# Reordered opening of the first sublayer: modulation sums, norm statistics, weight loads and first FFN tiles across the queues

A Trainium2 kernel in raw Bass, reviewed for correctness before it was run.

## The reference

~~~python
import jax, jax.numpy as jnp
from jax import lax
import numpy as np
D_MODEL = 1024
BATCH = 1
SEQ = 128
DEPTH = 2
DEC_BATCH = 1
DEC_SEQ = 256
PAST_LEN = 128
GRID_W = 64
N_HEADS = 8
N_KV_HEADS = 2
HEAD_DIM = 64
GQA_GROUP = N_HEADS // N_KV_HEADS
AXIS_ROPE_DIM = HEAD_DIM // 2
ROPE_THETA = 10000.0
Q_BLOCK = 128
ATT_Q = N_HEADS * HEAD_DIM
ATT_KV = N_KV_HEADS * HEAD_DIM
CONV_CH = 512
CONV_K = 31
FOURIER_GROUPS = 4
FOURIER_GROUP_CH = 128
FOURIER_CH = FOURIER_GROUPS * FOURIER_GROUP_CH
SGU_GROUPS = 4
SGU_GROUP_CH = 128
SGU_CH = SGU_GROUPS * SGU_GROUP_CH
CHUNK = 128
FFN_DIM = 2816
N_SUBLAYERS = 3
N_MOD = 3 * N_SUBLAYERS
EVEN_IN = ATT_Q + 2 * ATT_KV + 2 * CONV_CH
EVEN_OUT = ATT_Q + CONV_CH
ODD_IN = FOURIER_CH + 2 * SGU_CH
ODD_OUT = FOURIER_CH + SGU_CH
N_EVEN = (DEPTH + 1) // 2
N_ODD = DEPTH // 2
RMS_EPS = 1e-6
LN_EPS = 1e-5
kernel_name = 'hybrid_diffusion_prefix_trunk_step'
def rms_norm(x, g):
    xf = x.astype(jnp.float32)
    y = xf * lax.rsqrt(jnp.mean(xf * xf, axis=-1, keepdims=True) + RMS_EPS)
    return (y * g.astype(jnp.float32)).astype(x.dtype)
def layer_norm(x, g, b):
    xf = x.astype(jnp.float32)
    mu = jnp.mean(xf, axis=-1, keepdims=True)
    xc = xf - mu
    var = jnp.mean(xc * xc, axis=-1, keepdims=True)
    return (xc * lax.rsqrt(var + LN_EPS) * g.astype(jnp.float32) + b.astype(jnp.float32)).astype(x.dtype)
def adaln(cond, w, b):
    return (jax.nn.silu(cond) @ w + b).reshape(cond.shape[0], N_MOD, D_MODEL)
def modulate(x, g, shift, scale):
    return rms_norm(x, g) * (1 + scale) + shift
def swiglu(h, w_in, w_out):
    gate, up = jnp.split(h @ w_in, 2, axis=-1)
    return (jax.nn.silu(gate) * up) @ w_out
def rope_tables(rows):
    t = jnp.arange(rows * GRID_W)
    row = (t // GRID_W).astype(jnp.float32)
    col = (t % GRID_W).astype(jnp.float32)
    inv_freq = 1.0 / (ROPE_THETA ** (jnp.arange(0, AXIS_ROPE_DIM, 2, dtype=jnp.float32) / AXIS_ROPE_DIM))
    ang = jnp.concatenate([row[:, None] * inv_freq, col[:, None] * inv_freq], axis=-1)
    return jnp.cos(ang), jnp.sin(ang)
def apply_rope(x, cos, sin):
    xf = x.astype(jnp.float32).reshape(*x.shape[:-1], HEAD_DIM // 2, 2)
    x0, x1 = xf[..., 0], xf[..., 1]
    cs = cos[None, :, None, :]
    sn = sin[None, :, None, :]
    out = jnp.stack([x0 * cs - x1 * sn, x0 * sn + x1 * cs], axis=-1)
    return out.reshape(x.shape).astype(x.dtype)
def block_attention(q, k, v):
    bsz, lq = q.shape[0], q.shape[1]
    nb = lq // Q_BLOCK
    qb = q.reshape(bsz, nb, Q_BLOCK, N_KV_HEADS, GQA_GROUP, HEAD_DIM).swapaxes(0, 1)
    scale = HEAD_DIM ** -0.5
    def one_block(qblk):
        s = jnp.einsum('bqkgd,bskd->bkgqs', qblk, k).astype(jnp.float32) * scale
        p = jax.nn.softmax(s, axis=-1).astype(v.dtype)
        return jnp.einsum('bkgqs,bskd->bqkgd', p, v)
    out = lax.map(one_block, qb)
    return out.swapaxes(0, 1).reshape(bsz, lq, ATT_Q)
def depthwise_conv(x, w, b):
    y = lax.conv_general_dilated(
        x, w[:, None, :], window_strides=(1,), padding=[(CONV_K // 2, CONV_K // 2)],
        dimension_numbers=('NWC', 'WIO', 'NWC'), feature_group_count=x.shape[-1])
    return y + b
def even_mixer(h, w_in, w_out, q_g, k_g, conv_w, conv_b, cn_g, cn_b, rope, ctx_kv):
    bsz, length, _ = h.shape
    q, k, v, a = jnp.split(h @ w_in, [ATT_Q, ATT_Q + ATT_KV, ATT_Q + 2 * ATT_KV], axis=-1)
    q = rms_norm(q.reshape(bsz, length, N_HEADS, HEAD_DIM), q_g)
    k = rms_norm(k.reshape(bsz, length, N_KV_HEADS, HEAD_DIM), k_g)
    v = v.reshape(bsz, length, N_KV_HEADS, HEAD_DIM)
    if ctx_kv is None:
        own_kv = (k, v)
        attn = block_attention(q, k, v)
    else:
        cos, sin = rope
        ck, cv = ctx_kv
        attn = block_attention(apply_rope(q, cos, sin),
                               jnp.concatenate([ck, apply_rope(k, cos, sin)], axis=1),
                               jnp.concatenate([cv, v], axis=1))
        own_kv = None
    glu = a[..., :CONV_CH] * jax.nn.sigmoid(a[..., CONV_CH:])
    conv = jax.nn.silu(layer_norm(depthwise_conv(glu, conv_w, conv_b), cn_g, cn_b))
    return jnp.concatenate([attn, conv], axis=-1) @ w_out, own_kv
def odd_mixer(h, w_in, w_out, sn_g, sn_b, w_s, b_s):
    bsz, length, _ = h.shape
    f, u, v = jnp.split(h @ w_in, [FOURIER_CH, FOURIER_CH + SGU_CH], axis=-1)
    f = f.reshape(bsz, length, FOURIER_GROUPS, FOURIER_GROUP_CH).astype(jnp.float32)
    four = jnp.fft.fft2(f, axes=(1, 3), norm='ortho').real.astype(h.dtype).reshape(bsz, length, FOURIER_CH)
    v = layer_norm(v, sn_g, sn_b).reshape(bsz, length // CHUNK, CHUNK, SGU_GROUPS, SGU_GROUP_CH)
    v = jnp.einsum('gpq,bnqgc->bnpgc', w_s, v) + jnp.swapaxes(b_s, 0, 1)[:, :, None]
    sgu = u * v.reshape(bsz, length, SGU_CH)
    return jnp.concatenate([four, sgu], axis=-1) @ w_out, None
def macaron_layer(x, mod, norm_g, ffn_in, ffn_out, mixer):
    m = mod[:, :, None, :]
    x = x + 0.5 * m[:, 2] * swiglu(modulate(x, norm_g[0], m[:, 0], m[:, 1]), ffn_in[0], ffn_out[0])
    mixed, own_kv = mixer(modulate(x, norm_g[1], m[:, 3], m[:, 4]))
    x = x + m[:, 5] * mixed
    x = x + 0.5 * m[:, 8] * swiglu(modulate(x, norm_g[2], m[:, 6], m[:, 7]), ffn_in[1], ffn_out[1])
    return x, own_kv
def run_stream(x, cond, rope, ctx_k, ctx_v, w_mod, b_mod, norm_g, ffn_w_in, ffn_w_out,
               ev_w_in, ev_w_out, q_norm_g, k_norm_g, conv_w, conv_b, conv_norm_g, conv_norm_b,
               od_w_in, od_w_out, sgu_norm_g, sgu_norm_b, sgu_w, sgu_b):
    ks, vs = [], []
    for layer in range(DEPTH):
        mod = adaln(cond, w_mod[layer], b_mod[layer])
        j = layer // 2
        if layer % 2 == 0:
            ctx_kv = None if ctx_k is None else (ctx_k[:, j], ctx_v[:, j])
            def mixer(h):
                return even_mixer(h, ev_w_in[j], ev_w_out[j], q_norm_g[j], k_norm_g[j], conv_w[j],
                                  conv_b[j], conv_norm_g[j], conv_norm_b[j], rope, ctx_kv)
        else:
            def mixer(h):
                return odd_mixer(h, od_w_in[j], od_w_out[j], sgu_norm_g[j], sgu_norm_b[j],
                                 sgu_w[j], sgu_b[j])
        x, own_kv = macaron_layer(x, mod, norm_g[layer], ffn_w_in[layer], ffn_w_out[layer], mixer)
        if own_kv is not None:
            ks.append(own_kv[0])
            vs.append(own_kv[1])
    return x, ks, vs
def setup_inputs(seed: int = 0) -> dict:
    key = jax.random.key(seed)
    ks = jax.random.split(key, 25)
    def nrm(k, shape, s):
        return jax.random.normal(k, shape, jnp.float32) * s
    return {
        'x_prompt': nrm(ks[0], (BATCH, SEQ, D_MODEL), 1.0),
        'x_sample': nrm(ks[1], (DEC_BATCH, DEC_SEQ, D_MODEL), 1.0),
        'cache_k': nrm(ks[2], (DEC_BATCH, N_EVEN, PAST_LEN, N_KV_HEADS, HEAD_DIM), 1.0),
        'cache_v': nrm(ks[3], (DEC_BATCH, N_EVEN, PAST_LEN, N_KV_HEADS, HEAD_DIM), 1.0),
        'c': nrm(ks[4], (DEC_BATCH, D_MODEL), 1.0),
        'c_ctx': nrm(ks[5], (D_MODEL,), 1.0),
        'w_mod': nrm(ks[6], (DEPTH, D_MODEL, N_MOD * D_MODEL), 0.3 * D_MODEL ** -0.5),
        'b_mod': nrm(ks[7], (DEPTH, N_MOD * D_MODEL), 0.01),
        'norm_g': 1.0 + nrm(ks[8], (DEPTH, N_SUBLAYERS, D_MODEL), 0.05),
        'ffn_w_in': nrm(ks[9], (DEPTH, 2, D_MODEL, 2 * FFN_DIM), D_MODEL ** -0.5),
        'ffn_w_out': nrm(ks[10], (DEPTH, 2, FFN_DIM, D_MODEL), FFN_DIM ** -0.5),
        'ev_w_in': nrm(ks[11], (N_EVEN, D_MODEL, EVEN_IN), D_MODEL ** -0.5),
        'ev_w_out': nrm(ks[12], (N_EVEN, EVEN_OUT, D_MODEL), EVEN_OUT ** -0.5),
        'q_norm_g': 1.0 + nrm(ks[13], (N_EVEN, HEAD_DIM), 0.05),
        'k_norm_g': 1.0 + nrm(ks[14], (N_EVEN, HEAD_DIM), 0.05),
        'conv_w': nrm(ks[15], (N_EVEN, CONV_K, CONV_CH), CONV_K ** -0.5),
        'conv_b': nrm(ks[16], (N_EVEN, CONV_CH), 0.01),
        'conv_norm_g': 1.0 + nrm(ks[17], (N_EVEN, CONV_CH), 0.05),
        'conv_norm_b': nrm(ks[18], (N_EVEN, CONV_CH), 0.01),
        'od_w_in': nrm(ks[19], (N_ODD, D_MODEL, ODD_IN), D_MODEL ** -0.5),
        'od_w_out': nrm(ks[20], (N_ODD, ODD_OUT, D_MODEL), ODD_OUT ** -0.5),
        'sgu_norm_g': 1.0 + nrm(ks[21], (N_ODD, SGU_CH), 0.05),
        'sgu_norm_b': nrm(ks[22], (N_ODD, SGU_CH), 0.01),
        'sgu_w': nrm(ks[23], (N_ODD, SGU_GROUPS, CHUNK, CHUNK), CHUNK ** -0.5),
        'sgu_b': 1.0 + nrm(ks[24], (N_ODD, SGU_GROUPS, CHUNK), 0.01),
    }
def reference(x_prompt, x_sample, cache_k, cache_v, c, c_ctx, w_mod, b_mod, norm_g, ffn_w_in,
              ffn_w_out, ev_w_in, ev_w_out, q_norm_g, k_norm_g, conv_w, conv_b, conv_norm_g,
              conv_norm_b, od_w_in, od_w_out, sgu_norm_g, sgu_norm_b, sgu_w, sgu_b):
    weights = (w_mod, b_mod, norm_g, ffn_w_in, ffn_w_out, ev_w_in, ev_w_out, q_norm_g, k_norm_g,
               conv_w, conv_b, conv_norm_g, conv_norm_b, od_w_in, od_w_out, sgu_norm_g,
               sgu_norm_b, sgu_w, sgu_b)
    y_prompt, ctx_ks, ctx_vs = run_stream(x_prompt, c_ctx[None, :], None, None, None, *weights)
    new_cache_k = jnp.stack(ctx_ks, axis=1)
    new_cache_v = jnp.stack(ctx_vs, axis=1)
    rows = x_sample.shape[1] // GRID_W
    rope = rope_tables(rows)
    y_sample, _, _ = run_stream(x_sample, c, rope, cache_k, cache_v, *weights)
    return (y_prompt, y_sample, new_cache_k, new_cache_v)
_drawn_inputs = setup_inputs
def setup_inputs(seed=0):
    import zlib
    import numpy as np
    out = dict(_drawn_inputs(seed))
    spreads = {}
    factors = {'cache_k': 8.0,
     'cache_v': 8.0,
     'b_mod': 3.836,
     'q_norm_g': 8.0,
     'conv_b': 8.0,
     'conv_norm_g': 8.0,
     'conv_norm_b': 8.0,
     'sgu_norm_g': 8.0,
     'sgu_norm_b': 8.0,
     'sgu_b': 8.0}
    for name, (base, spread) in spreads.items():
        noise = np.random.default_rng([zlib.crc32(name.encode()), seed]).standard_normal(out[name].shape)
        drawn = base * np.exp(spread * noise) if base else spread * noise
        out[name] = __import__('jax').numpy.asarray(drawn.astype(out[name].dtype))
    for name, factor in factors.items():
        out[name] = (out[name] * factor).astype(out[name].dtype)
    return out
~~~

## The kernel before

This version passed the check below.

Parts that the change does not touch are left out, as marked.

~~~python
from contextlib import ExitStack
import numpy as np
import concourse.bass as bass
import concourse.mybir as mybir
FP32 = mybir.dt.float32
F32R = mybir.dt.float32r
ALU = mybir.AluOpType
ACT = mybir.ActivationFunctionType
AX = mybir.AxisListType
P = 128
D_MODEL, CTX, LAT, PAST = 1024, 128, 256, 128
TOK = CTX + LAT
TT = TOK // P
SEGS = [(0, 0, CTX), (1, CTX, TOK)]
KT = D_MODEL // P
FFN = 2816
FT = FFN // P
HEADS, KV_HEADS, HD = 8, 2, 64
QT = HEADS * HD // P
GRID_W, THETA = 64, 10000.0
CONV_CH, CONV_K = 512, 31
CT = CONV_CH // P
PADW = CONV_K // 2
PAD_AT = [PADW, 2 * PADW + CTX]
PAD_N = 3 * PADW + TOK
CONV_N = PAD_N - (CONV_K - 1)
CONV_AT = [0, CTX + PADW]
N_MOD = 9
N_SUB = 6
MODT = N_MOD * KT
RMS_EPS, LN_EPS = 1e-6, 1e-5
EARLY_TAPS = 3
POOL_TILES, TAP_BUFS = [0, 3], 2
DVE_TILES = [1, 2]
RING = 4
MRING = 5
TRING = 6
STEP_TILES = [1, 2, 1, 2]
UNIT = 2048
HALF = UNIT // 2
FFN_OUT_UNITS = FT // 2
FFN_UNITS = FT + FFN_OUT_UNITS
# ... lines 43 to 45 left out
UNITS = sum(_sizes)
PAIR = 2 * P
PAIR_TILES = 2
LOOPS = (FT - 2) // RING
FIRST_TILES = KT * PAIR_TILES
MOD_TILES = 2 * MODT - FIRST_TILES
TILES_BEFORE = {0: 3, 2: 0, 3: 0, 5: 2}
TILE_LOOPS = {0: LOOPS, 2: LOOPS, 3: LOOPS, 5: 1}
TILES_OUT = {0: [2] * 7 + [1, 0, 0], 2: [1, 1] + [0] * 8, 3: [2] * 5 + [0] * 5, 5: [0] * 10}
# ... lines 55 to 59 left out
LAYER_PAIRS = MODT // PAIR_TILES
FFN_OF = {0: (0, 0), 2: (0, 1), 3: (1, 0), 5: (1, 1)}
COND_ROWS = 32
A_BMOD, A_NORM_G, A_ROWS = 0, MODT, MODT + N_SUB * KT
B_BMOD, B_CONV_B = 0, MODT
B_CN_G, B_CN_B, B_SN_G, B_SN_B = (B_CONV_B + CT * i for i in range(1, 5))
B_QG = B_CONV_B + 5 * CT
B_KG, B_ROWS = B_QG + 1, B_QG + 2
R_SWAP, R_COS, R_SIN, R_N = 0, P, P + LAT, P + 2 * LAT
F_CH, F_LAT, F_CTX, F_N = 0, 2 * P, 2 * P + 4 * LAT, 2 * P + 4 * LAT + 2 * P
def shape_constants():
# ... lines 71 to 75 left out
    freq = (1.0 / np.float32(THETA) ** (np.arange(0, half, 2, dtype=np.float32) / np.float32(half))).astype(np.float32)
    ang = np.concatenate([row[:, None] * freq, col[:, None] * freq], axis=-1)
    cos = np.repeat(np.cos(ang), 2, axis=1).T
    sin = np.repeat(np.sin(ang), 2, axis=1).T * np.tile([-1.0, 1.0], half)[:, None]
    rope = np.concatenate([swap, np.tile(cos, (2, 1)), np.tile(sin, (2, 1))], axis=1)
# ... lines 81 to 123 left out
def build(nc, cache_k, cache_v, c, c_ctx, sgu_w, sgu_b, k_ident, k_rope, k_fourier, w_units, w_pairs, w_rows,
          x_cols, cond_cols, cols_a, cols_b, conv_cols, y_cols, new_cache_k, new_cache_v):
    ctx = ExitStack()
    with ctx:
        def sb(name, shape, dt=FP32, stack=ctx):
            return stack.enter_context(nc.sbuf_tensor(name, shape, dt))
        def sem(name):
            return ctx.enter_context(nc.semaphore(name))
# ... lines 132 to 143 left out
        eps = sb("eps", [P, 1])
        vec_a = sb("vec_a", [P, A_ROWS])
        vec_b = sb("vec_b", [P, B_ROWS])
        conv_wt = sb("conv_wt", [P, CT, CONV_K])
# ... lines 148 to 150 left out
        mod_part = sb("mod_part", [P, 2, PAIR])
        scale_bias = sb("scale_bias", [P, KT])
        mod_cols = sb("mod_cols", [P, 2 * MODT, 2])
        m_shift = sb("m_shift", [P, N_SUB, KT, 2])
# ... lines 155 to 207 left out
        ps = ctx.enter_context(nc.psum_tensor("ps", [P, 8, 512], FP32))
# ... lines 209 to 221 left out
        const_in, cond_in = sem("const_in"), sem("cond_in")
        x_in = [sem(f"x_in{h}") for h in range(2)]
        vectors_in = sem("vectors_in")
        setup = sem("setup")
        pick_ready = sem("pick_ready")
        cond_ready = sem("cond_ready")
        x_ready = sem("x_ready")
        y_done = sem("y_done")
        half_ready = sem("half_ready")
        sq_done, stat_done, root_done, rms_done, bc_done = (
            sem(n) for n in ("sq_done", "stat_done", "root_done", "rms_done", "bc_done"))
        full_done, a_hi_done, a_ready = sem("full_done"), sem("a_hi_done"), sem("a_ready")
        dve_self = sem("dve_self")
        acc_done = sem("acc_done")
        silu_done, h_hi_done = sem("silu_done"), sem("h_hi_done")
# ... lines 237 to 248 left out
        tap_ready, tap_added = sem("tap_ready"), sem("tap_added")
        ln_mean_done, ln_xc, ln_sq, ln_stat, ln_ms, ln_root, ln_diag, ln_bc, ln_y = (
            sem(n) for n in ("ln_mean_done", "ln_xc", "ln_sq", "ln_stat", "ln_ms", "ln_root",
                             "ln_diag", "ln_bc", "ln_y"))
        ln_out = sem("ln_out")
        conv_summed, v_summed = sem("conv_summed"), sem("v_summed")
        ln_added = sem("ln_added")
        o_in, o_copied, o_t, o_tc, o_z_done, o_z_copied, o_sgu, o_bias, o_four = (
            sem(n) for n in ("o_in", "o_copied", "o_t", "o_tc", "o_z_done", "o_z_copied", "o_sgu", "o_bias",
                             "o_four"))
        block = ctx.enter_context(nc.Block())
        def slot(u):
            return u % RING
        def probs(m):
            return e_sig if m % 2 else prob
        def conv_sum():
            return rot[:].rearrange("p a b -> p (a b)")[:, 0:CONV_N]
        def mod_rows(b):
            return m_raw[:, b // 2, b % 2 * D_MODEL:(b % 2 + 1) * D_MODEL]
        def cond_row(cnd):
            return mod_rows(TRING + cnd)
        def row_products():
            return mod_rows(TRING + 2)
        def first_pair(k):
            return m_raw[:, k, :] if k < MRING else p_raw[:, k - MRING, :]
        @block.sync
        def _(sp):
            def load_unit(u, i=0):
                sp.wait_ge(unit_done, u + 1 + RING * i)
                sp.dma_start(w_raw[:, slot(u), :].unsqueeze(1),
                             w_units[bass.ds(u + i * RING, 1)].rearrange("u p n -> p u n")).then_inc(raw_in[slot(u)], 16)
            def load_pair(k):
                sp.dma_start(first_pair(k), w_pairs[k]).then_inc(pair_in[k], 16)
            def load_tile(n, i=0):
                sp.wait_ge(tile_used, n + 1 + sum(STEP_TILES) * i)
                sp.dma_start(mod_rows(n % TRING).unsqueeze(1),
                             w_rows[bass.ds(n + sum(STEP_TILES) * i, 1)].rearrange("t p n -> p t n")
                             ).then_inc(tile_in[n % TRING], 16)
            def load_ffn(s):
                u0, n = UNIT0[s], TILE0[s]
                if s == 0:
                    load_unit(u0)
                    load_pair(0)
                    load_pair(1)
                    load_unit(u0 + 1)
                    for k in range(2, KT):
                        load_pair(k)
                    load_unit(u0 + 2)
                    for dst, src in ((vec_b[:], cols_b), (conv_wt[:], conv_cols)):
                        sp.dma_start(dst, src).then_inc(vectors_in, 16)
                    sp.wait_ge(mod_used, MRING)
                    for cnd, src in enumerate((c_ctx.unsqueeze(0), c)):
                        sp.dma_start(cond_row(cnd), src.to_broadcast([P, D_MODEL])).then_inc(rows_in, 16)
                else:
                    load_unit(u0)
                    load_unit(u0 + 1)
                    load_unit(u0 + 2)
                for _ in range(TILES_BEFORE[s]):
                    load_tile(n)
                    n += 1
                done = 0
                for rounds, with_tiles in ((TILE_LOOPS[s], True), (LOOPS - TILE_LOOPS[s], False)):
                    if rounds:
                        with sp.Fori(0, rounds) as i:
                            for b in range(RING):
                                load_unit(u0 + 3 + RING * done + b, i)
                                if with_tiles:
                                    for t in range(STEP_TILES[b]):
                                        load_tile(n + sum(STEP_TILES[:b]) + t, i)
                        done += rounds
                n += sum(STEP_TILES) * TILE_LOOPS[s]
                for j, tiles in enumerate(TILES_OUT[s]):
                    load_unit(u0 + FT + 1 + j)
                    for _ in range(tiles):
                        load_tile(n)
                        n += 1
            sp.dma_start(cond_raw[:], cond_cols).then_inc(cond_in, 16)
            sp.dma_start(ident[:], k_ident).then_inc(const_in, 16)
            sp.dma_start(vec_a[:], cols_a).then_inc(vectors_in, 16)
            for h in range(2):
                half = slice(h * KT // 2, (h + 1) * KT // 2)
                sp.dma_start(x[:, half, :], x_cols[:, half, :]).then_inc(x_in[h], 16)
            load_ffn(0)
            u = UNIT0[1]
            for n in range(5):
                load_unit(u + n)
            sp.wait_ge(a_ready, 2 * KT)
# ... lines 336 to 354 left out
            for d in range(KT):
                sp.wait_ge(x_ready, KT * N_SUB + d + 1)
                sp.dma_start(y_cols[:, d, :], x[:, d, :]).then_inc(out_done, 16)
            sp.wait_ge(out_done, 16 * KT)
            sp.wait_ge(cache_out, 32)
        @block.gpsimd
        def _(pool):
# ... lines 362 to 365 left out
            def add_squares(n):
                for d in range(1, ADDED):
# ... lines 368 to 370 left out
                    first = n_sq[:, 0, :] if d == 1 else n_acc[:]
                    nc.gpsimd.tensor_tensor(n_acc[:], first, n_sq[:, d, :], ALU.add).then_inc(acc_done, 1)
            add_squares(1)
            pool.wait_ge(unit_done, RING + UNIT0[1])
# ... lines 375 to 381 left out
            for m, j in enumerate(POOL_TILES):
                acc = conv[:, j, :]
                for k in range(1, CONV_K):
                    n = m * (CONV_K - 1) + k - 1
                    pool.wait_ge(tap_ready, m * CONV_K + k + 1)
                    if n:
                        pool.wait_ge(tap_added, n)
                    nc.gpsimd.tensor_tensor(acc, acc, taps_buf[:, n % TAP_BUFS, :], ALU.add).then_inc(tap_added, 1)
            pool.wait_ge(tap_added, len(POOL_TILES) * (CONV_K - 1))
            def add_channel_squares(m, sq):
                for j in range(1, CT):
                    pool.wait_ge(ln_sq, CT * m + j + 1)
                    if m or j > 1:
                        pool.wait_ge(ln_added, (CT - 1) * m + j - 1)
                    nc.gpsimd.tensor_tensor(sq[:, 0, :], sq[:, 0, :], sq[:, j, :], ALU.add).then_inc(ln_added, 1)
            add_channel_squares(0, qk_sq)
            pool.wait_ge(ln_added, CT - 1)
# ... lines 399 to 401 left out
            for j in range(1, CT):
# ... lines 403 to 405 left out
                nc.gpsimd.tensor_tensor(o_vn[:, 0, 0:TOK], o_v[:, 0, :] if j == 1 else o_vn[:, 0, 0:TOK], o_v[:, j, :],
                                        ALU.add).then_inc(v_summed, 1)
            pool.wait_ge(v_summed, CT - 1)
            add_channel_squares(1, o_sq)
# ... lines 410 to 412 left out
        def _(act):
# ... lines 414 to 416 left out
            for i in range(2):
                nc.scalar.activation(cond[:, :, i:i + 1], cond_raw[:, i * KT:(i + 1) * KT].unsqueeze(2),
                                     ACT.Silu).then_inc(cond_ready, 1)
            def split(u, i=0):
                act.wait_ge(raw_in[slot(u)], 16 * (u // RING + 1) + 16 * i)
# ... lines 422 to 425 left out
            def norm_stats(n):
                preload(n, ACT.Sqrt)
                for d in range(KT):
# ... lines 429 to 432 left out
                    for lo, hi in pieces:
                        if lo or len(pieces) == 1:
                            act.wait_ge(x_ready, KT * n + d + 1)
                        ins = nc.scalar.activation(n_sq[:, d, lo:hi], x[:, d, lo:hi], ACT.Square)
                    ins.then_inc(sq_done, 1)
# ... lines 438 to 508 left out
            for n in range(2, 5):
# ... lines 510 to 512 left out
                for h in range(2):
                    m = 2 * (n - 2) + h
                    tile = (QT, None, 0, 1, 2, 3)[m]
                    dst = v_raw[:] if tile is None else qk[:, tile, :]
                    nc.scalar.activation(dst, ps[:, QKV_BANK[n] + h, 0:TOK], ACT.Copy).then_inc(qk_copied, 1)
                    if tile is not None:
                        act.wait_ge(qk_copied, m + 1)
                        nc.scalar.activation(qk_sq[:, tile, :], dst, ACT.Square).then_inc(qk_sq_done, 1)
# ... lines 521 to 648 left out
        def _(dve):
            self_n = [0]
            def mark(ins):
                ins.then_inc(dve_self, 1)
                self_n[0] += 1
                return self_n[0]
            def split(u, i=0):
                dve.wait_ge(hi_done, u + 1 + RING * i)
                nc.vector.tensor_tensor(w_lo[:, slot(u), :], w_raw[:, slot(u), :], w_hi[:, slot(u), :].bitcast(FP32),
                                        ALU.subtract).then_inc(lo_done, 1)
            def part_copy(k):
                dve.wait_ge(mod_used, k + 1)
                if k >= 2:
                    dve.wait_ge(cols_done, k - 1)
                nc.vector.tensor_copy(mod_part[:, k % 2, :], ps[:, SUM_BANK[k % 2], 0:PAIR]).then_inc(part_copied, 1)
            def first_modulation(k):
                dve.wait_ge(cols_done, k + 1)
                nc.vector.tensor_scalar(m_shift[:, 0, k, :], ps[:, 7, 0:2], vec_a[:, A_BMOD + k:A_BMOD + k + 1], None, ALU.add)
                nc.vector.tensor_scalar(m_scale[:, 0, k, :], ps[:, 7, 2:4], scale_bias[:, k:k + 1],
                                        vec_a[:, A_NORM_G + k:A_NORM_G + k + 1], ALU.add, ALU.mult).then_inc(first_mods, 1)
            def mod_tile(n, i=0):
                step = sum(STEP_TILES)
# ... lines 671 to 679 left out
            def bias(s, which):
                layer, m = s // 3, 3 * (s % 3) + which
                v, base = (vec_a, A_BMOD) if layer == 0 else (vec_b, B_BMOD)
                return v[:, base + m * KT:base + (m + 1) * KT].unsqueeze(2).to_broadcast([P, KT, 2])
            def raw_mod(s, which):
                t = (s // 3) * MODT + (3 * (s % 3) + which) * KT
                return mod_cols[:, t:t + KT, :]
            def modulation_in(s):
                mod_ready((3 * s + 2) * KT)
                mark(nc.vector.tensor_tensor(m_shift[:, s], raw_mod(s, 0), bias(s, 0), ALU.add))
                dve.wait_ge(dve_self, mark(nc.vector.tensor_tensor(m_scale[:, s], raw_mod(s, 1), bias(s, 1), ALU.add)))
                g = vec_a[:, A_NORM_G + s * KT:A_NORM_G + (s + 1) * KT].unsqueeze(2).to_broadcast([P, KT, 2])
                dve.wait_ge(dve_self, mark(nc.vector.scalar_tensor_tensor(
                    m_scale[:, s], m_scale[:, s], 1.0, g, ALU.add, ALU.mult)))
            def modulation_gate(s):
                mod_ready(3 * (s + 1) * KT)
                n = mark(nc.vector.tensor_tensor(m_gate[:, s], raw_mod(s, 2), bias(s, 2), ALU.add))
                dve.wait_ge(dve_self, n)
                if s % 3 != 1:
                    dve.wait_ge(dve_self, mark(nc.vector.tensor_scalar(m_gate[:, s], m_gate[:, s], 0.5, None, ALU.mult)))
            def residual(s, d):
                for cnd, lo, hi in SEGS:
                    ins = nc.vector.scalar_tensor_tensor(x[:, d, lo:hi], ps[:, d, lo:hi], m_gate[:, s, d, cnd:cnd + 1],
                                                         x[:, d, lo:hi], ALU.mult, ALU.add)
                    if d == KT - 1 and cnd == 0:
                        ins.then_inc(half_ready, 1)
                ins.then_inc(x_ready, 1)
            def inverse_rms(n):
                dve.wait_ge(root_done, n + 1)
# ... lines 709 to 715 left out
            def low(n, d):
                for cnd, lo, hi in SEGS:
                    dve.wait_ge(a_hi_done, 2 * (KT * n + d) + cnd + 1)
                    ins = nc.vector.scalar_tensor_tensor(a_lo[:, d, lo:hi], n_full[:, d, lo:hi],
                                                         m_shift[:, n, d, cnd:cnd + 1],
                                                         a_hi[:, d, lo:hi].bitcast(FP32), ALU.add, ALU.subtract)
                ins.then_inc(a_ready, 1)
            def norm(n):
# ... lines 724 to 730 left out
            def ffn(s):
# ... lines 732 to 741 left out
                                            ALU.subtract).then_inc(h_ready, 1)
                    for tile in tiles:
                        mod_tile(tile, i)
                step(0, 0, 0, [])
                if s == 0:
                    dve.wait_ge(silu_rows, 2)
                step(1, 1, 0, range(n, n + TILES_BEFORE[s]))
                n += TILES_BEFORE[s]
                done = 0
                for rounds, with_tiles in ((TILE_LOOPS[s], True), (LOOPS - TILE_LOOPS[s], False)):
                    if rounds:
                        with dve.Fori(0, rounds) as i:
                            for b in range(RING):
                                at = n + sum(STEP_TILES[:b])
                                step(2 + RING * done + b, (2 + b) % RING, i, range(at, at + STEP_TILES[b] * with_tiles))
                        done += rounds
                n += sum(STEP_TILES) * TILE_LOOPS[s]
                for j, tiles in enumerate(TILES_OUT[s]):
                    if u0 + FT + 2 + j < UNITS:
                        split(u0 + FT + 2 + j)
                    for _ in range(tiles):
                        mod_tile(n)
                        n += 1
                if s < 5:
                    modulation_in(s + 1)
                modulation_gate(s)
                if s < 5:
                    split(u0 + FFN_UNITS + 1)
                for d in range(KT):
                    if d < KT - 1:
                        dve.wait_ge(y_done, (KT - 1) * f + M_Y[s] + d + 1)
                    else:
                        dve.wait_ge(unit_done, RING + u0 + FFN_UNITS)
                    residual(s, d)
            dve.sem_inc(lo_done, RING)
            dve.sem_inc(tile_used, TRING)
            dve.sem_inc(prod_done, RING)
            dve.sem_inc(h_ready, 1)
            dve.wait_ge(const_in, 16)
            nc.vector.tensor_reduce(mod_pick[:], ident[:].rearrange("p (a b) -> p b a", a=4)[:, 0:2, :], axis=AX.X,
                                    op=ALU.add).then_inc(pick_ready, 1)
            for h in range(2):
                dve.wait_ge(x_in[h], 16)
                dve.sem_inc(x_ready, KT // 2)
            dve.wait_ge(vectors_in, 16)
            dve.wait_ge(dve_self, mark(nc.vector.tensor_scalar(
                scale_bias[:], vec_a[:, A_BMOD + KT:A_BMOD + 2 * KT], 1.0, None, ALU.add)))
            for d in range(1, KT):
                dve.wait_ge(sq_done, d + 1)
                if d > 1:
                    dve.wait_ge(first_sums, d - 1)
                nc.vector.tensor_tensor(n_acc[:], n_sq[:, 0, :] if d == 1 else n_acc[:], n_sq[:, d, :],
                                        ALU.add).then_inc(first_sums, 1)
            inverse_rms(0)
            part_copy(0)
            split(0)
            first_modulation(0)
            part_copy(1)
            dve.wait_ge(first_mods, 1)
            scaled(0, 0)
            low(0, 0)
            first_modulation(1)
            dve.wait_ge(first_mods, 2)
            scaled(0, 1)
            low(0, 1)
            part_copy(2)
            split(1)
            first_modulation(2)
            for k in range(2, KT):
                dve.wait_ge(first_mods, k + 1)
                scaled(0, k)
                if k + 1 < KT:
                    part_copy(k + 1)
                low(0, k)
                if k + 1 < KT:
                    first_modulation(k + 1)
            split(2)
            dve.wait_ge(vectors_in, 48)
            ffn(0)
            inverse_rms(1)
            norm(1)
            u = UNIT0[1]
            tap_at = {}
            def taps(j, k0, k1):
                for k in range(k0, k1):
                    if k == 0:
                        ins = nc.vector.tensor_scalar(conv[:, j, :], padded[:, j, 0:CONV_N], conv_wt[:, j, 0:1],
                                                      vec_b[:, B_CONV_B + j:B_CONV_B + j + 1], ALU.mult, ALU.add)
                    else:
                        dve.wait_ge(dve_self, tap_at[j])
                        ins = nc.vector.scalar_tensor_tensor(conv[:, j, :], padded[:, j, k:k + CONV_N],
                                                             conv_wt[:, j, k:k + 1], conv[:, j, :], ALU.mult, ALU.add)
                    if k < CONV_K - 1:
                        tap_at[j] = mark(ins)
                    else:
                        ins.then_inc(conv_done, 1)
            def glu_mul(j):
                dve.wait_ge(sig_done, j + 1)
                dve.wait_ge(e_zero, 1)
                for sgm, lo, hi in SEGS:
                    ins = nc.vector.tensor_tensor(padded[:, j, PAD_AT[sgm]:PAD_AT[sgm] + hi - lo],
                                                  e_sig[:, j % 2, lo:hi], ps[:, GLU_BANK[j], lo:hi], ALU.mult)
# ... lines 844 to 856 left out
            NS = 2 * TT * (QT + 1)
            dve.wait_ge(qk_stat, 1)
            nc.vector.tensor_scalar(stat[:, 0:NS], ps[:, 6, 0:NS], 1.0 / HD, RMS_EPS, ALU.mult, ALU.add).then_inc(qk_ms, 1)
            dve.wait_ge(qk_root, 1)
            dve.wait_ge(dve_self, mark(nc.vector.reciprocal(stat_row[:, 0:NS], stat_row[:, 0:NS])))
            nc.vector.tensor_copy(qk_wide[:], stat_row[:, 0:NS].unsqueeze(2).to_broadcast([P, NS, HD])).then_inc(qk_wide_done, 1)
            split(u + 7)
# ... lines 864 to 871 left out
            dve.wait_ge(qk_normed, QT + 1)
            a = mark(nc.vector.tensor_tensor(rot[:], qk[:, :, CTX:], rope[:, R_COS:R_COS + LAT].unsqueeze(1)
                                             .to_broadcast([P, QT + 1, LAT]), ALU.mult))
            dve.wait_ge(dve_self, a)
            dve.wait_ge(swap_done, 1)
            for lo, hi, bank in SWAP_BANKS:
                n = hi - lo
                a = mark(nc.vector.tensor_tensor(qk[:, lo:hi, CTX:], ps[:, bank, 0:n * LAT].rearrange("p (c b) -> p c b", c=n),
                                                 rope[:, R_SIN:R_SIN + LAT].unsqueeze(1).to_broadcast([P, n, LAT]), ALU.mult))
            dve.wait_ge(dve_self, a)
            nc.vector.tensor_tensor(qk[:, :, CTX:], qk[:, :, CTX:], rot[:], ALU.add).then_inc(roped, 1)
            dve.wait_ge(roped, 1)
            for g in range(KV_HEADS):
                for o in range(2):
                    nc.vector.tensor_copy(kdup[o * HD:(o + 1) * HD, g, 0:TOK], qk[g * HD:(g + 1) * HD, QT, :]).then_inc(roped, 1)
            def attention(m):
# ... lines 888 to 890 left out
                dve.wait_ge(score_done, m + 1)
                a = mark(nc.vector.tensor_reduce(smax[:, at], ps[:, bank:bank + 2, 0:width], axis=AX.X, op=ALU.max))
                dve.wait_ge(dve_self, a)
                nc.vector.tensor_scalar(smaxn[:, at], smax[:, at], -(HD ** -0.5), None, ALU.mult).then_inc(max_done, 1)
            def normalize(m):
                width = CTX if m % TT == 0 else LAT + PAST
                dve.wait_ge(exp_done, m + 1)
                dve.wait_ge(dve_self, mark(nc.vector.reciprocal(srec[:, 2 * m:2 * m + 2], ssum[:, 2 * m:2 * m + 2])))
                for h in range(2):
                    buf = probs(m)[:, h, 0:width]
                    ins = nc.vector.tensor_scalar(buf, buf, srec[:, 2 * m + h:2 * m + h + 1], None, ALU.mult)
                ins.then_inc(prob_done, 1)
            def mix_low(j, src):
# ... lines 904 to 922 left out
            dve.wait_ge(tap_added, CONV_K - 1)
            dve.wait_ge(dve_self, mark(nc.vector.tensor_tensor(conv_sum(), conv[:, 0, :], conv[:, 1, :], ALU.add)))
            dve.wait_ge(dve_self, mark(nc.vector.tensor_tensor(conv_sum(), conv_sum(), conv[:, 2, :], ALU.add)))
            dve.wait_ge(tap_added, len(POOL_TILES) * (CONV_K - 1))
            nc.vector.tensor_tensor(conv_sum(), conv_sum(), conv[:, 3, :], ALU.add).then_inc(conv_summed, 1)
            def layer_norm(m, src, dst, sq, at):
                dve.wait_ge(ln_mean_done, m + 1)
# ... lines 930 to 934 left out
            def layer_norm_scale(m, bank, diag):
                dve.wait_ge(ln_stat, m + 1)
                nc.vector.tensor_scalar(stat[:, 0:TT], ps[:, bank, 0:TT], 1.0 / CONV_CH, LN_EPS, ALU.mult, ALU.add).then_inc(ln_ms, 1)
                dve.wait_ge(ln_root, m + 1)
                dve.wait_ge(dve_self, mark(nc.vector.reciprocal(stat[:, 8:8 + TT], stat_row[:, 0:TT])))
                for tt in range(TT):
                    ins = nc.vector.tensor_scalar(diag[:, tt, :], ident[:], stat[:, 8 + tt:9 + tt], None, ALU.mult)
                ins.then_inc(ln_diag, 1)
            mix_low(QT - 1, ps[:, (QT - 1) % 2, 0:TOK])
# ... lines 944 to 993 left out
            for g in range(CT):
                dve.wait_ge(o_sgu, g + 1)
                a = mark(nc.vector.tensor_tensor(o_sq[:, g, :].rearrange("p (a b) -> p a b", a=TT),
                                                 ps[:, g, 0:TOK].rearrange("p (a b) -> p a b", a=TT),
                                                 bs[:, g:g + 1, :].to_broadcast([P, TT, P]), ALU.add))
                dve.wait_ge(dve_self, a)
                dve.wait_ge(o_copied, 12)
                nc.vector.tensor_tensor(o_sq[:, g, :], o_sq[:, g, :], o_u[:, g, :], ALU.mult).then_inc(o_bias, 1)
# ... lines 1002 to 1020 left out
        def _(pe):
# ... lines 1022 to 1035 left out
            def first_units(u, banks, n, together=True):
# ... lines 1037 to 1049 left out
                for k in range(KT):
                    pe.wait_ge(a_ready, KT * n + k + 1)
                    for m in range(2):
# ... lines 1053 to 1055 left out
                        if k == KT - 1:
                            ins.then_inc(unit_done, 1)
            def mod_sums(k):
                pe.wait_ge(pair_in[k], 16)
                if k >= 2:
# ... lines 1061 to 1082 left out
            def norm_sums(n):
# ... lines 1084 to 1088 left out
                token_sums(ps[:, 0, :], n_sq[:, KT - 1, :], 2, True).then_inc(stat_done, 1)
            def norm_spread(n):
                pe.wait_ge(rms_done, n + 1)
                for tt in range(TT):
                    ins = mm(ps[:, BC_BANK[min(n, 1)][min(tt, 1)], tt * P:(tt + 1) * P], stat[:, 8 + tt:9 + tt].to_broadcast([P, P]), ident[:],
                             start=True, stop=True)
                    if tt != 1:
                        ins.then_inc(bc_done, 1)
            def keep_busy(n):
                for _ in range(n):
                    mm(ps[:, IDLE_BANK, 0:P], ones[:], ident[:], start=True, stop=True)
            def norm(n):
                norm_sums(n)
                keep_busy(BUSY_SUMS)
                norm_spread(n)
                keep_busy(BUSY_SPREAD)
            def ffn(s):
                u0, f = UNIT0[s], FFN_AT[s]
# ... lines 1107 to 1120 left out
                            if first and h == 0 and d % 2 == 0:
                                pe.wait_ge(prod_done, RING + FT * f + FT - {4: 3, 6: 2, 0: 1, 2: 0}[d])
                            ins = three(ps[:, d:d + 1, 0:TOK], tile_of(w_hi, u, h * KT + d), tile_of(w_lo, u, h * KT + d),
                                        mhi, mlo, first and h == 0, False)
                    ins.then_inc(unit_done, 1)
                pe.wait_ge(h_ready, 1 + FT * f + 2)
                out_unit(u0 + FT, 0, 0, True)
                pe.wait_ge(h_ready, 1 + FT * (f + 1))
                rounds = (FFN_OUT_UNITS - 2) // RING
                with pe.Fori(0, rounds) as i:
                    for b in range(RING):
                        out_unit(u0 + FT + 1 + b, 1 + b, i)
                for t in range(1 + RING * rounds, FFN_OUT_UNITS - 1):
                    out_unit(u0 + FT + t, t, 0)
                u = u0 + FFN_UNITS - 1
                pe.wait_ge(lo_done, RING + u + 1)
                for d in range(KT):
                    for h in range(2):
                        ft = FT - 2 + h
                        ins = three(ps[:, d, 0:TOK], tile_of(w_hi, u, h * KT + d), tile_of(w_lo, u, h * KT + d),
                                    h_hi[:, ft, :], h_lo[:, ft, :], False, h == 1)
                    ins.then_inc(y_done if d < KT - 1 else unit_done, 1)
            def proj_out(u, kt0, d0, last, ready, beside=None):
                pe.wait_ge(lo_done, RING + u + 1)
                for d in range(4):
                    for k in range(4):
                        if d == 0:
                            pe.wait_ge(mix_ready, ready + k + 1)
                        at = k * 4 + d
                        ins = three(ps[:, d0 + d, 0:TOK], tile_of(w_hi, u, at), tile_of(w_lo, u, at),
                                    a_hi[:, kt0 + k, :], a_lo[:, kt0 + k, :], not last and k == 0, last and k == 3)
                    if last:
                        ins.then_inc(y_done if d < 3 else unit_done, 1)
                    if d == 2 and beside is not None:
                        beside()
                if not last:
                    ins.then_inc(unit_done, 1)
            pe.sem_inc(unit_done, RING)
            pe.wait_ge(setup, 4)
            pe.wait_ge(const_in, 16)
            keep_busy(BUSY_OPENING)
            pe.wait_ge(first_sums, KT - 1)
            token_sums(ps[:, 0, :], n_acc[:], 0, True).then_inc(stat_done, 1)
            keep_busy(BUSY_SUMS)
            norm_spread(0)
            pe.wait_ge(cond_ready, 2)
            mod_sums(0)
            pe.wait_ge(pick_ready, 1)
            mod_columns(0)
            mod_sums(1)
            mod_columns(1)
            def first_tile(m, k):
                if k == 0:
                    pe.wait_ge(lo_done, RING + m + 1)
                for h in range(2):
                    ins = three(ps[:, 2 * m + h, 0:TOK], tile_of(w_hi, m, h * KT + k), tile_of(w_lo, m, h * KT + k),
                                a_hi[:, k, :], a_lo[:, k, :], k == 0, k == KT - 1)
                if k == KT - 1:
                    ins.then_inc(unit_done, 1)
            for k in range(KT):
                if k + 2 < KT:
                    mod_sums(k + 2)
                pe.wait_ge(a_ready, k + 1)
                first_tile(0, k)
                if k:
                    first_tile(1, k - 1)
                if k + 2 < KT:
                    mod_columns(k + 2)
            first_tile(1, KT - 1)
            ffn(0)
            norm(1)
            u = UNIT0[1]
            first_units(u, GLU_BANK, 1, False)
            in_unit(u + 2, QKV_BANK[2])
            in_unit(u + 3, QKV_BANK[3])
            def qk_sums(j):
                pe.wait_ge(qk_sq_done, (j + 1) % (QT + 1) + 1)
                for tt in range(TT):
                    n = 2 * (TT * j + tt)
                    ins = mm(ps[:, 6, n:n + 2], qk_sq[:, j, tt * P:(tt + 1) * P], pick_half[:], start=True, stop=True)
                return ins
            pe.wait_ge(e_zero, 4)
            pe.wait_ge(glu_done, 2)
            qk_sums(QT)
            in_unit(u + 4, QKV_BANK[4])
            qk_sums(0)
            qk_sums(1)
            pe.wait_ge(e_in, 48)
            pe.wait_ge(qk_copied, 4)
            nc.tensor.transpose(ps[:, 2, 0:P], ck_nat[:], ident[:])
            for tt in range(TT):
                ins = nc.tensor.transpose(ps[:, 3, tt * P:(tt + 1) * P], v_raw[:, tt * P:(tt + 1) * P], ident[:])
            ins.then_inc(e_t, 1)
            qk_sums(2)
            qk_sums(3).then_inc(qk_stat, 1)
            in_unit(u + 5, GLU_BANK[2])
            pe.wait_ge(qk_copied, QT + 2)
            pe.wait_ge(qk_wide_done, 1)
            pe.wait_ge(kdup_done, 4)
            for j in range(QT + 1):
                for tt in range(TT):
                    n = 2 * (TT * j + tt)
                    ins = mm(ps[:, BC_BANKS[j], tt * P:(tt + 1) * P], qk_wide[:, n:n + 2, :].rearrange("p a b -> p (a b)"),
                             ident[:], start=True, stop=True)
                ins.then_inc(qk_bc, 1)
            pe.wait_ge(qk_normed, 3)
            for lo, hi, bank in SWAP_BANKS:
                for j in range(lo, hi):
                    pe.wait_ge(qk_normed, j + 1)
                    ins = mm(ps[:, bank, (j - lo) * LAT:(j - lo + 1) * LAT], rope[:, R_SWAP:R_SWAP + P], qk[:, j, CTX:],
# ... lines 1231 to 1364 left out
FFN_AT = {0: 0, 2: 1, 3: 2, 5: 3}
M_Y = {0: 0, 2: 6, 3: 6, 5: 12}
O_BANK = [0, 2, 6, 0, 2, 6]
O_ZBANK = [0, 1, 2, 3, 5, 0]
O_VBANK = [7, 1, 2]
GLU_BANK = [0, 6, 4, 6]
QKV_BANK = {2: 2, 3: 4, 4: 0}
BC_BANKS = [0, 1, 2, 3, 7]
SWAP_BANKS = [(0, 2, 2), (2, 4, 0), (4, 5, 1)]
ADDED = KT - 2
BUSY_OPENING = 22
IDLE_BANK, BUSY_SUMS, BUSY_SPREAD = 1, 2, 6
SCORE_BANK = [4, 2]
PAIR_STEPS = QT * TT
SUM_BANK = [6, 4]
BC_BANK = [(5, 5), (4, 5)]
_INS = ["cache_k", "cache_v", "c", "c_ctx", "sgu_w", "sgu_b"]
_VECTORS = ["b_mod", "norm_g", "conv_b", "conv_norm_g", "conv_norm_b", "sgu_norm_g", "sgu_norm_b", "q_norm_g", "k_norm_g"]
_PROJECTIONS = ["ffn_w_in", "ffn_w_out", "ev_w_in", "ev_w_out", "od_w_in", "od_w_out"]
_OUTS = [(P, KT, TOK), (1, 1, CTX, KV_HEADS, HD), (1, 1, CTX, KV_HEADS, HD)]
def kernel(**inputs):
# ... lines 1386 to 1398 left out
    named["cols_b"] = columns(vectors["b_mod"][1], *(vectors[n] for n in _VECTORS[2:7]),
                              *(np.tile(vectors[n], 2) for n in _VECTORS[7:]))
    named["conv_cols"] = np.ascontiguousarray(np.asarray(inputs["conv_w"])[0].reshape(CONV_K, CT, P).transpose(2, 1, 0))
    arrays, args = {}, []
    for name, a in named.items():
        arrays[f"in_{name}"] = a
        args.append(nc.dram_tensor(f"in_{name}", a.shape, mybir.dt.from_np(a.dtype), kind="ExternalInput").ap())
    for i, shape in enumerate(_OUTS):
        args.append(nc.dram_tensor(f"out_{i}", shape, FP32, kind="ExternalOutput").ap())
# ... lines 1408 to 1413 left out
~~~

## The change

The change shortens the start-up path before the first FFN. The first modulation pair is loaded ahead of the first weight unit, and TensorE sums it while VectorE is still accumulating squares. Its columns are formed before the inverse RMS is spread, so the first scale and shift are ready when the spread lands. VectorE releases each half of `x` as it arrives and waits for `scale_bias` only where it is used. The second FFN tile trails the first by two steps instead of one, giving its low-part split more time.

~~~diff
--- before.py
+++ after.py
@@ -286,13 +286,14 @@
                              ).then_inc(tile_in[n % TRING], 16)
             def load_ffn(s):
                 u0, n = UNIT0[s], TILE0[s]
                 if s == 0:
+                    load_pair(0)
                     load_unit(u0)
-                    load_pair(0)
                     load_pair(1)
+                    load_pair(2)
                     load_unit(u0 + 1)
-                    for k in range(2, KT):
+                    for k in range(3, KT):
                         load_pair(k)
                     load_unit(u0 + 2)
                     for dst, src in ((vec_b[:], cols_b), (conv_wt[:], conv_cols)):
                         sp.dma_start(dst, src).then_inc(vectors_in, 16)
@@ -779,27 +780,29 @@
             dve.sem_inc(h_ready, 1)
             dve.wait_ge(const_in, 16)
             nc.vector.tensor_reduce(mod_pick[:], ident[:].rearrange("p (a b) -> p b a", a=4)[:, 0:2, :], axis=AX.X,
                                     op=ALU.add).then_inc(pick_ready, 1)
-            for h in range(2):
-                dve.wait_ge(x_in[h], 16)
-                dve.sem_inc(x_ready, KT // 2)
             dve.wait_ge(vectors_in, 16)
-            dve.wait_ge(dve_self, mark(nc.vector.tensor_scalar(
-                scale_bias[:], vec_a[:, A_BMOD + KT:A_BMOD + 2 * KT], 1.0, None, ALU.add)))
+            biased = mark(nc.vector.tensor_scalar(scale_bias[:], vec_a[:, A_BMOD + KT:A_BMOD + 2 * KT], 1.0, None, ALU.add))
+            dve.wait_ge(x_in[0], 16)
+            dve.sem_inc(x_ready, KT // 2)
             for d in range(1, KT):
+                if d == KT // 2:
+                    dve.wait_ge(x_in[1], 16)
+                    dve.sem_inc(x_ready, KT // 2)
                 dve.wait_ge(sq_done, d + 1)
                 if d > 1:
                     dve.wait_ge(first_sums, d - 1)
                 nc.vector.tensor_tensor(n_acc[:], n_sq[:, 0, :] if d == 1 else n_acc[:], n_sq[:, d, :],
                                         ALU.add).then_inc(first_sums, 1)
+            part_copy(0)
             inverse_rms(0)
-            part_copy(0)
-            split(0)
+            dve.wait_ge(dve_self, biased)
             first_modulation(0)
-            part_copy(1)
             dve.wait_ge(first_mods, 1)
             scaled(0, 0)
+            split(0)
+            part_copy(1)
             low(0, 0)
             first_modulation(1)
             dve.wait_ge(first_mods, 2)
             scaled(0, 1)
@@ -1158,16 +1161,15 @@
             pe.sem_inc(unit_done, RING)
             pe.wait_ge(setup, 4)
             pe.wait_ge(const_in, 16)
             keep_busy(BUSY_OPENING)
+            pe.wait_ge(cond_ready, 2)
+            mod_sums(0)
             pe.wait_ge(first_sums, KT - 1)
             token_sums(ps[:, 0, :], n_acc[:], 0, True).then_inc(stat_done, 1)
-            keep_busy(BUSY_SUMS)
-            norm_spread(0)
-            pe.wait_ge(cond_ready, 2)
-            mod_sums(0)
             pe.wait_ge(pick_ready, 1)
             mod_columns(0)
+            norm_spread(0)
             mod_sums(1)
             mod_columns(1)
             def first_tile(m, k):
                 if k == 0:
@@ -1181,12 +1183,13 @@
                 if k + 2 < KT:
                     mod_sums(k + 2)
                 pe.wait_ge(a_ready, k + 1)
                 first_tile(0, k)
-                if k:
-                    first_tile(1, k - 1)
+                if k >= 2:
+                    first_tile(1, k - 2)
                 if k + 2 < KT:
                     mod_columns(k + 2)
+            first_tile(1, KT - 2)
             first_tile(1, KT - 1)
             ffn(0)
             norm(1)
             u = UNIT0[1]
~~~

## The check

The check is the build for the chip, then a run in the instruction-level simulator with its race detector on. The run must end, and the outputs must be finite and agree with the reference within bounds. The ways it can end:

A. it passes
B. a data race: two accesses to the same memory (SBUF, PSUM or DRAM) that nothing orders, a PSUM bank conflict among them
C. a semaphore race: a wait that different increments can meet, or an increment or clear that is not ordered with a wait and can change what the wait sees
D. deadlock or hang: instructions wait on each other for ever, whether the build finds the cycle, the simulator stops, or the run times out
E. NaN or inf turns up in an output or on the way
F. wrong values: finite, but they differ from the reference by more than the check allows
G. a read of memory that was never written or still holds another tile's data, or an access out of bounds
H. the build refuses the kernel: no space, an operand or instruction that the hardware rules do not allow, or a check of the builder such as low-precision accumulation
I. the chip stops the program with an error

## The review, before the run

**PSUM bank 5: norm spread against the first `scaled`.** This is the riskiest place.
- `BC_BANK = [(5, 5), (4, 5)]` puts both token segments of norm 0 in bank 5. Later norms use banks 4 and 5.
- `norm_spread` issues three matmuls and raises `bc_done` after tt=0 and tt=2 (`if tt != 1`). Count 1 therefore means only columns 0:128 are written, and tt=1 and tt=2 are still to write 128:384 of the same bank.
- Before, TensorE ran `norm_spread(0)`, `mod_sums(0)`, `mod_columns(0)`. VectorE reached `scaled(0, 0)` only after `cols_done` 1, which in PE order implied all three spread matmuls had finished.
- Now `mod_columns(0)` precedes `norm_spread(0)`. `cols_done` 1 and `first_mods` 1 say nothing about the spread, so only the `bc_done` wait in `scaled` remains.
- The body of `scaled` is left out. The two increments, the two-bank layout for later norms and the per-segment wait in `low` (`2 * (KT * n + d) + cnd + 1`) suggest a wait of `2 * n + cnd + 1`.
- With that wait, segment 0 starts at `bc_done` 1 and VectorE reads bank 5, columns 0:128, while TensorE writes columns 128:384. The bytes differ but the bank and partitions are the same. The Trainium skill's PSUM page says such a pair collides even at disjoint columns.
- Timing does not hide it. After `rms_done`, VectorE has only two tiny tensor_scalars before `scaled`, while TensorE has three 128-column fp32 matmuls. The old `split(0)` and `part_copy(1)` that stood between them have moved behind `scaled`.
- The place is safe only if the hidden wait asks for 2 at segment 0. The old order never needed that.

**Other PSUM banks.**
- Bank 6: `mod_sums(0)` writes it, and `part_copy(0)` waits `mod_used` 1. Safe.
- Bank 7: `mod_columns(0)` is its first writer. `part_copy(1)` still follows `first_modulation(0)` on VectorE, so `part_copied` 2 protects the next write if `mod_columns` waits for it.
- Bank 0: the token sums are consumed before `first_tile(0, 0)`, through root, rms and `a_ready`. Safe.
- Banks 2 and 3: the delayed `first_tile(1, ...)` covers k=0..5 inside the loop and 6, 7 after it. Each k occurs once, with start at 0 and stop at 7.
- Bank 1: the dropped `keep_busy` only removes idle writes.

**Deadlock.**
- `mod_sums(0)` needs `cond_ready` 2 and `pair_in[0]`. Neither depends on VectorE sums.
- VectorE's d=1..3 need `sq_done` 2..4, served by the first four `x_ready`. The second four are given at d=4, before `sq_done` 5 is awaited.
- `part_copy(0)` precedes `inverse_rms(0)`, so `mod_columns(0)` can finish and `norm_spread(0)` then meets `rms_done`.
- `part_copy(1)` needs `mod_used` 2, issued after the spread. `scaled(0, 0)` needs only the spread. There is no cycle.
- Moving VectorE's `split(0)` behind `scaled(0, 0)` is safe: TensorE first waits for `lo_done` in `first_tile(0, 0)`, after `norm_spread(0)`.
- `first_tile(1, 0)` waits `lo_done` 6, and `split(1)` comes before `low(0, 2)`, which gives `a_ready` 3.

**Semaphores.**
- `x_ready` still gets 4+4 from VectorE alone.
- `dve_self` reaches `biased` before `first_modulation(0)` reads `scale_bias`, and the wait is still there.
- `vectors_in` 16 is awaited earlier than before, against the same three DMAs.
- `unit_done` keeps its order: tile 0, then tile 1.
- Each pair has its own `pair_in[k]`, so the DMA reorder changes no count.

**Buffers, shapes and numerics.** The first-pair destinations are disjoint and the `mod_used` ≥ `MRING` gate is unchanged. Operands and summation order within each bank are the same, and no dtype changes.

Least trusted: the `norm_spread(0)` to `scaled(0, 0)` handover in bank 5.

A 0.31, B 0.58, C 0.03, D 0.03, E 0.01, F 0.02, G 0.01, H 0.005, I 0.005

Forecast: B.

## The result

The version failed with a semaphore race.

~~~text
SemaphoreRace: SP (I-71) increments semaphore 134:vectors_in from 16 to 32 and is not ordered after DVE (I-2386)'s wait for it >= 16, which can be met by SP (I-54) (incremented it to 16) and also by this update: on hardware the wait may pass after either.
~~~

## The repair

A later version passed the same check. Against the failing version:

~~~diff
--- before.py
+++ after.py
@@ -215,19 +215,19 @@
         tile_in = [sem(f"tile_in{i}") for i in range(TRING)]
         half_used, tile_used = sem("half_used"), sem("tile_used")
         rows_in, silu_rows = sem("rows_in"), sem("silu_rows")
         part_copied = sem("part_copied")
         cols_done = sem("cols_done")
         first_mods = sem("first_mods")
         first_sums = sem("first_sums")
         const_in, cond_in = sem("const_in"), sem("cond_in")
         x_in = [sem(f"x_in{h}") for h in range(2)]
-        vectors_in = sem("vectors_in")
+        vec_a_in, vectors_in = sem("vec_a_in"), sem("vectors_in")
         setup = sem("setup")
         pick_ready = sem("pick_ready")
         cond_ready = sem("cond_ready")
         x_ready = sem("x_ready")
         y_done = sem("y_done")
         half_ready = sem("half_ready")
         sq_done, stat_done, root_done, rms_done, bc_done = (
             sem(n) for n in ("sq_done", "stat_done", "root_done", "rms_done", "bc_done"))
         full_done, a_hi_done, a_ready = sem("full_done"), sem("a_hi_done"), sem("a_ready")
@@ -319,19 +319,19 @@
                         done += rounds
                 n += sum(STEP_TILES) * TILE_LOOPS[s]
                 for j, tiles in enumerate(TILES_OUT[s]):
                     load_unit(u0 + FT + 1 + j)
                     for _ in range(tiles):
                         load_tile(n)
                         n += 1
             sp.dma_start(cond_raw[:], cond_cols).then_inc(cond_in, 16)
             sp.dma_start(ident[:], k_ident).then_inc(const_in, 16)
-            sp.dma_start(vec_a[:], cols_a).then_inc(vectors_in, 16)
+            sp.dma_start(vec_a[:], cols_a).then_inc(vec_a_in, 16)
             for h in range(2):
                 half = slice(h * KT // 2, (h + 1) * KT // 2)
                 sp.dma_start(x[:, half, :], x_cols[:, half, :]).then_inc(x_in[h], 16)
             load_ffn(0)
             u = UNIT0[1]
             for n in range(5):
                 load_unit(u + n)
             sp.wait_ge(a_ready, 2 * KT)
             sp.wait_ge(unit_done, RING + UNIT0[1])
@@ -775,19 +775,19 @@
                         dve.wait_ge(unit_done, RING + u0 + FFN_UNITS)
                     residual(s, d)
             dve.sem_inc(lo_done, RING)
             dve.sem_inc(tile_used, TRING)
             dve.sem_inc(prod_done, RING)
             dve.sem_inc(h_ready, 1)
             dve.wait_ge(const_in, 16)
             nc.vector.tensor_reduce(mod_pick[:], ident[:].rearrange("p (a b) -> p b a", a=4)[:, 0:2, :], axis=AX.X,
                                     op=ALU.add).then_inc(pick_ready, 1)
-            dve.wait_ge(vectors_in, 16)
+            dve.wait_ge(vec_a_in, 16)
             biased = mark(nc.vector.tensor_scalar(scale_bias[:], vec_a[:, A_BMOD + KT:A_BMOD + 2 * KT], 1.0, None, ALU.add))
             dve.wait_ge(x_in[0], 16)
             dve.sem_inc(x_ready, KT // 2)
             for d in range(1, KT):
                 if d == KT // 2:
                     dve.wait_ge(x_in[1], 16)
                     dve.sem_inc(x_ready, KT // 2)
                 dve.wait_ge(sq_done, d + 1)
                 if d > 1:
@@ -813,19 +813,19 @@
             for k in range(2, KT):
                 dve.wait_ge(first_mods, k + 1)
                 scaled(0, k)
                 if k + 1 < KT:
                     part_copy(k + 1)
                 low(0, k)
                 if k + 1 < KT:
                     first_modulation(k + 1)
             split(2)
-            dve.wait_ge(vectors_in, 48)
+            dve.wait_ge(vectors_in, 32)
             ffn(0)
             inverse_rms(1)
             norm(1)
             u = UNIT0[1]
             tap_at = {}
             def taps(j, k0, k1):
                 for k in range(k0, k1):
                     if k == 0:
                         ins = nc.vector.tensor_scalar(conv[:, j, :], padded[:, j, 0:CONV_N], conv_wt[:, j, 0:1],
@@ -841,19 +841,19 @@
             def glu_mul(j):
                 dve.wait_ge(sig_done, j + 1)
                 dve.wait_ge(e_zero, 1)
                 for sgm, lo, hi in SEGS:
                     ins = nc.vector.tensor_tensor(padded[:, j, PAD_AT[sgm]:PAD_AT[sgm] + hi - lo],
                                                   e_sig[:, j % 2, lo:hi], ps[:, GLU_BANK[j], lo:hi], ALU.mult)
                 ins.then_inc(glu_done, 1)
             split(u + 2)
             glu_mul(0)
-            dve.wait_ge(vectors_in, 48)
+            dve.wait_ge(vectors_in, 32)
             split(u + 3)
             glu_mul(1)
             dve.wait_ge(glu_done, 2)
             taps(1, 0, 8)
             split(u + 4)
             taps(1, 8, 18)
             split(u + 5)
             taps(1, 18, 28)
             split(u + 6)
~~~

## Which parts matter

Each of these was run through the same check:

- the repair without its part at lines 328 to 328 (from `sp.dma_start(vec_a[:], cols_a).then_inc(vectors_in, 16)`) of the failing version: deadlocked ("DeadlockException: Deadlock detected! / simulate(): machine quiescent with 28 timeline(s) still parked — deadlock: /   core 0 I-2386: parked on SemWait { wait: SyncWait { sync_type: semaphore, id: 134, ant_name: Some("vec_a_in"), wait_mode: sem_ge_imm, wait_value: Some(16), wait_reg: None }, receive_overhead_ns: 7 }")
- the repair without its part at lines 784 to 784 (from `dve.wait_ge(vectors_in, 16)`) of the failing version: failed with a semaphore race ("SemaphoreRace: DVE (I-2386) waits for semaphore $135 vectors_in >= 16, which can be met by SP (I-71) (incremented it to 16) and also by SP (I-72) (incremented it to 32): on hardware the wait may pass after either.")
- the repair without its part at lines 822 to 822 (from `dve.wait_ge(vectors_in, 48)`) of the failing version: deadlocked ("DeadlockException: Deadlock detected! / simulate(): machine quiescent with 42 timeline(s) still parked — deadlock: /   core 0 I-1037: parked on SemWait { wait: SyncWait { sync_type: semaphore, id: 154, ant_name: Some("prod_done"), wait_mode: sem_ge_imm, wait_value: Some(5), wait_reg: None }, receive_overhead_ns: 8 }")
- the repair without its part at lines 850 to 850 (from `dve.wait_ge(vectors_in, 48)`) of the failing version: deadlocked ("DeadlockException: Deadlock detected! / simulate(): machine quiescent with 44 timeline(s) still parked — deadlock: /   core 0 I-1282: parked on SemWait { wait: SyncWait { sync_type: semaphore, id: 106, ant_name: Some("unit_done"), wait_mode: sem_ge_imm, wait_value: Some(41), wait_reg: None }, receive_overhead_ns: 8 }")
- only the part of the repair at lines 224 to 224 (from `vectors_in = sem("vectors_in")`) of the failing version: failed with a semaphore race, as before
- only the part of the repair at lines 822 to 822 (from `dve.wait_ge(vectors_in, 48)`) of the failing version: failed with a semaphore race, as before

## Why

**The fault.** Three DMAs share `vectors_in`, each adding 16. `sp.dma_start(vec_a[:], cols_a).then_inc(vectors_in, 16)` comes early in the SP queue. The loads of `vec_b` and `conv_wt` come after the eight pairs and the three units in `load_ffn(0)`. VectorE waits for a partial value, `dve.wait_ge(vectors_in, 16)`, before it reads `vec_a` to form `scale_bias`. Later it waits for the full 48.

A partial value is safe only if no later increment can be what meets it. The message names the update to 16 as I-54, the `vec_a` load. I-71 takes the count from 16 to 32 and is the next load on that semaphore, `vec_b`.

Nothing makes SP wait for VectorE before I-71. The loads of the first three weight units wait on `unit_done`, and `pe.sem_inc(unit_done, RING)` supplies those opening counts without VectorE. `load_pair` has no wait. `sp.wait_ge(mod_used, MRING)` stands after the `vec_b` and `conv_wt` loads. So I-71 is not ordered after the wait, and the wait could pass on either update.

**What the change did.** The SP side had no such order before the change either. The difference lies on VectorE: the earlier version waited on `x_in[0]` and `x_in[1]` before `vectors_in`. SP issues both `x` loads after the `vec_a` load, so by then the checker could count that load as finished and the value 16 as already reached. The change moved `dve.wait_ge(vectors_in, 16)` ahead of both waits. That this is how the checker accepted the old order is inferred by elimination. No run shows its rule, and putting the wait back behind the `x_in` waits was not run.

**The repair.** It gives `vec_a` its own semaphore, `vec_a_in`, with one DMA and one wait value. `vectors_in` keeps two DMAs, and its waits become the full total of 32. This cures the fault, because each wait now needs every increment its semaphore ever receives. The early wait stays where the change put it.

The runs of parts show that the four tested edits belong together:
- Without the edit of the DMA line, nothing increments `vec_a_in`. VectorE's I-2386 parks at 16 for ever.
- Without the edit of the early wait, I-2386 still waits for `vectors_in` 16, now fed only by I-71 and I-72. The checker reports that either can meet it. That wait would not cover `vec_a` at all.
- Without either edit of a 48, VectorE comes to a wait for 48 where only 2 × 16 = 32 ever arrives. The reports, `prod_done` at 5 and `unit_done` at 41, name waits on other semaphores. By the arithmetic these are knock-on.
- The declaration alone, or one 48 changed alone, leaves the original race.

**What has nothing to do with it.** The repair leaves the new TensorE order, the trailing second tile, the DMA order of the pairs and the split `x_ready` increments as they were, and it passes. What `scaled` waits for is in left-out lines and stays unknown.

## On a chip

It could do harm. The Trainium skill's DMA page says that a semaphore shared by DMAs in flight can reach its threshold through a later DMA's early engine completions, and reports stale partitions from this on trn2; here that would put bytes of `vec_a` that have not landed into `scale_bias`. The many large loads between `vec_a` and `vec_b` in the SP queue should make it unlikely, and no chip run is shown.

## The review in hindsight

The review touched the faulty line and passed over it: "`vectors_in` 16 is awaited earlier than before, against the same three DMAs." It assumed that an unchanged set of increments leaves an unchanged meaning. With three DMAs on one semaphore, 16 is a partial value, and it needed the question of which increments can meet it.

Two readings would have answered that. First, no wait in SP's queue between the `vec_a` and `vec_b` loads depends on VectorE, since `mod_used` is awaited only afterwards. Second, the diff moves the wait ahead of the two `x_in` waits, the only VectorE waits before it on DMAs issued after the `vec_a` load. Letter C was given 0.03.

The forecast of B rested on a guess at the left-out body of `scaled`. The repaired version keeps `mod_columns(0)` ahead of `norm_spread(0)` and passes, so bank 5 was not a fault under this check. Naming that handover as resting on left-out lines was fair. Giving it 0.58 put a guess above a visible wait in the diff.

## What to carry to other kernels

When a change moves a semaphore wait earlier, list every increment of that semaphore and ask which of them could meet the waited value, not only whether the total is right. A wait for a partial count on a semaphore shared by several DMAs needs something that holds the later DMAs back until the wait has passed or the first has finished, or proof that the first has already finished; the completion of a later load in the same queue is not such proof in general, since completion is not first-in, first-out per issuing engine. Where one load must be awaited before the others, give it its own semaphore, and lower each wait for the old one's full total to its new total: leaving either 48 in place deadlocked. Check also that every reader of the split-off load is still ordered after the new semaphore, since the lowered waits no longer count that load's increment.
